# Sharing the low-part weight split of the k and v projections between VectorE and GpSimd

A Trainium2 kernel in raw Bass, reviewed for correctness before it was run.

## The reference

~~~python
import math
import jax, jax.numpy as jnp
from jax import lax
import numpy as np
D_MODEL = 1024
BATCH = 1
SEQ = 256
DEPTH = 2
N_A_LAYERS = DEPTH // 2
N_B_LAYERS = DEPTH - N_A_LAYERS
HEAD_DIM = 64
RWKV_HEADS = D_MODEL // HEAD_DIM
DECAY_LORA = 64
AAA_LORA = 64
GATE_LORA = 160
ATTN_HEADS = D_MODEL // HEAD_DIM
KV_HEADS = 4
GROUP = ATTN_HEADS // KV_HEADS
WINDOW = 128
BLOCK = 128
D_FF = 2816
CONV_WIDTH = 3
RMS_EPS = 1e-6
GN_EPS = 64e-5
NEG_INF = -1e30
def rms_norm(x, g):
    xf = x.astype(jnp.float32)
    y = xf * lax.rsqrt(jnp.mean(xf * xf, axis=-1, keepdims=True) + RMS_EPS)
    return (y * g.astype(jnp.float32)).astype(x.dtype)
def conv_ffn(x, w_up, conv_w, conv_b, w_down):
    h = x @ w_up
    c = h.shape[-1]
    h = lax.conv_general_dilated(
        h, conv_w[:, None, :].astype(h.dtype), window_strides=(1,),
        padding=[(CONV_WIDTH - 1, 0)], dimension_numbers=('NWC', 'WIO', 'NWC'),
        feature_group_count=c) + conv_b
    a, u = jnp.split(h, 2, axis=-1)
    return (jax.nn.gelu(a, approximate=True) * u) @ w_down
def rwkv7_time_mix(x, mu, w_rkv, w_decay0, w_decay1, w_decay2, a0, a1, a2, g1, g2,
                   k_k, k_a, r_k, gn_g, gn_b, w_o):
    B, T, D = x.shape
    H, N = RWKV_HEADS, HEAD_DIM
    f32 = jnp.float32
    xx = jnp.pad(x, ((0, 0), (1, 0), (0, 0)))[:, :-1] - x
    xr, xw, xk, xv, xa, xg = [x + xx * mu[i] for i in range(6)]
    r = xr @ w_rkv[0]
    k = xk @ w_rkv[1]
    v = xv @ w_rkv[2]
    w = -jax.nn.softplus(-(w_decay0 + jnp.tanh(xw @ w_decay1) @ w_decay2)) - 0.5
    a = jax.nn.sigmoid(a0 + (xa @ a1) @ a2)
    g = jax.nn.sigmoid(xg @ g1) @ g2
    heads = lambda z: z.reshape(B, T, H, N).astype(f32)
    kk = heads(k * k_k)
    kk = kk * lax.rsqrt(jnp.maximum(jnp.sum(kk * kk, axis=-1, keepdims=True), 1e-24))
    k = k * (1 + (a - 1) * k_a)
    r_h, k_h, v_h, a_h = heads(r), heads(k), heads(v), heads(a)
    decay = jnp.exp(-jnp.exp(heads(w)))
    vec_a, vec_b = -kk, kk * a_h
    def step(S, inp):
        r_t, d_t, k_t, v_t, a_t, b_t = inp
        sa = jnp.einsum('bhij,bhj->bhi', S, a_t)
        S = (S * d_t[:, :, None, :] + sa[..., None] * b_t[:, :, None, :]
             + v_t[..., None] * k_t[:, :, None, :])
        return S, jnp.einsum('bhij,bhj->bhi', S, r_t)
    seq_first = lambda z: jnp.moveaxis(z, 1, 0)
    state0 = jnp.zeros((B, H, N, N), f32)
    _, y = lax.scan(step, state0, tuple(seq_first(z) for z in (r_h, decay, k_h, v_h, vec_a, vec_b)))
    y = jnp.moveaxis(y, 0, 1)
    mean = jnp.mean(y, axis=-1, keepdims=True)
    var = jnp.mean(jnp.square(y - mean), axis=-1, keepdims=True)
    y = ((y - mean) * lax.rsqrt(var + GN_EPS)).reshape(B, T, D)
    y = y * gn_g.astype(f32) + gn_b.astype(f32)
    bonus = jnp.sum(r_h * k_h * r_k.astype(f32), axis=-1, keepdims=True) * v_h
    y = y + bonus.reshape(B, T, D)
    return (y * g.astype(f32)).astype(x.dtype) @ w_o
def shared_kv(h, kv_g, w_kv):
    B, T, _ = h.shape
    kv = rms_norm(h, kv_g) @ w_kv
    k, v = jnp.split(kv, 2, axis=-1)
    return k.reshape(B, T, KV_HEADS, HEAD_DIM), v.reshape(B, T, KV_HEADS, HEAD_DIM)
def swa_sink_attention(x, k, v, w_q, sinks, w_o):
    B, T, D = x.shape
    nb = T // BLOCK
    q = (x @ w_q).reshape(B, nb, BLOCK, KV_HEADS, GROUP, HEAD_DIM)
    def band(z):
        zp = jnp.pad(z, ((0, 0), (BLOCK, 0), (0, 0), (0, 0))).reshape(B, nb + 1, BLOCK, KV_HEADS, HEAD_DIM)
        return jnp.concatenate([zp[:, :-1], zp[:, 1:]], axis=2)
    kb, vb = band(k), band(v)
    s = jnp.einsum('bnqhgd,bnkhd->bnhgqk', q, kb).astype(jnp.float32) * (HEAD_DIM ** -0.5)
    q_pos = jnp.arange(BLOCK)[:, None]
    k_pos = jnp.arange(2 * BLOCK)[None, :] - BLOCK
    rel = q_pos - k_pos
    in_window = (rel >= 0) & (rel < WINDOW)
    blk = jnp.arange(nb)[:, None, None]
    mask = in_window[None] & ((blk > 0) | (k_pos[None] >= 0))
    s = jnp.where(mask[None, :, None, None], s, NEG_INF)
    sk = sinks.astype(jnp.float32).reshape(1, 1, KV_HEADS, GROUP, 1, 1)
    m = jnp.maximum(jnp.max(s, axis=-1, keepdims=True), sk)
    p = jnp.exp(s - m)
    denom = jnp.sum(p, axis=-1, keepdims=True) + jnp.exp(sk - m)
    o = jnp.einsum('bnhgqk,bnkhd->bnqhgd', (p / denom).astype(vb.dtype), vb)
    return o.reshape(B, T, ATTN_HEADS * HEAD_DIM) @ w_o
def first_inputs(seed: int = 0) -> dict:
    key = jax.random.key(seed)
    ks = jax.random.split(key, 27)
    nrm = lambda k, shape, scale: jax.random.normal(k, shape, jnp.float32) * scale
    D, NA, NB = D_MODEL, N_A_LAYERS, N_B_LAYERS
    return {
        'x': nrm(ks[0], (BATCH, SEQ, D), 1.0),
        'norm_g': 1.0 + nrm(ks[1], (DEPTH, 4, D), 0.05),
        'mu': jax.random.uniform(ks[2], (NA, 6, D), jnp.float32),
        'w_rkv': nrm(ks[3], (NA, 3, D, D), D ** -0.5),
        'w_decay0': jax.random.uniform(ks[4], (NA, D), jnp.float32, -6.5, -1.5),
        'w_decay1': nrm(ks[5], (NA, D, DECAY_LORA), D ** -0.5),
        'w_decay2': nrm(ks[6], (NA, DECAY_LORA, D), 0.1 * DECAY_LORA ** -0.5),
        'a0': nrm(ks[7], (NA, D), 0.1),
        'a1': nrm(ks[8], (NA, D, AAA_LORA), D ** -0.5),
        'a2': nrm(ks[9], (NA, AAA_LORA, D), 0.5 * AAA_LORA ** -0.5),
        'g1': nrm(ks[10], (NA, D, GATE_LORA), D ** -0.5),
        'g2': nrm(ks[11], (NA, GATE_LORA, D), GATE_LORA ** -0.5),
        'k_k': 0.85 + nrm(ks[12], (NA, D), 0.05),
        'k_a': 1.0 + nrm(ks[13], (NA, D), 0.05),
        'r_k': nrm(ks[14], (NA, RWKV_HEADS, HEAD_DIM), 0.1),
        'gn_g': 1.0 + nrm(ks[15], (NA, D), 0.05),
        'gn_b': nrm(ks[16], (NA, D), 0.01),
        'w_o_rwkv': nrm(ks[17], (NA, D, D), D ** -0.5),
        'kv_g': 1.0 + nrm(ks[18], (D,), 0.05),
        'w_kv': nrm(ks[19], (D, 2 * KV_HEADS * HEAD_DIM), D ** -0.5),
        'w_q': nrm(ks[20], (NB, D, ATTN_HEADS * HEAD_DIM), D ** -0.5),
        'sinks': nrm(ks[21], (NB, ATTN_HEADS), 0.5),
        'w_o_attn': nrm(ks[22], (NB, ATTN_HEADS * HEAD_DIM, D), (ATTN_HEADS * HEAD_DIM) ** -0.5),
        'w_up': nrm(ks[23], (DEPTH, D, 2 * D_FF), D ** -0.5),
        'conv_w': nrm(ks[24], (DEPTH, CONV_WIDTH, 2 * D_FF), CONV_WIDTH ** -0.5),
        'conv_b': nrm(ks[25], (DEPTH, 2 * D_FF), 0.01),
        'w_down': nrm(ks[26], (DEPTH, D_FF, D), D_FF ** -0.5),
    }
def first_block(x, norm_g, mu, w_rkv, w_decay0, w_decay1, w_decay2, a0, a1, a2, g1, g2,
              k_k, k_a, r_k, gn_g, gn_b, w_o_rwkv, kv_g, w_kv, w_q, sinks, w_o_attn,
              w_up, conv_w, conv_b, w_down):
    k_sh = v_sh = None
    for l in range(DEPTH):
        h = rms_norm(x, norm_g[l, 0])
        if l < N_A_LAYERS:
            i = l
            h = rwkv7_time_mix(h, mu[i], w_rkv[i], w_decay0[i], w_decay1[i], w_decay2[i],
                               a0[i], a1[i], a2[i], g1[i], g2[i], k_k[i], k_a[i], r_k[i],
                               gn_g[i], gn_b[i], w_o_rwkv[i])
        else:
            j = l - N_A_LAYERS
            h = swa_sink_attention(h, k_sh, v_sh, w_q[j], sinks[j], w_o_attn[j])
        x = x + rms_norm(h, norm_g[l, 1])
        h = conv_ffn(rms_norm(x, norm_g[l, 2]), w_up[l], conv_w[l], conv_b[l], w_down[l])
        x = x + rms_norm(h, norm_g[l, 3])
        if l == N_A_LAYERS - 1:
            k_sh, v_sh = shared_kv(x, kv_g, w_kv)
    return x
N_MIXERS = 2
CHUNK = 128
GMLP_WIDTH = 2 * D_MODEL
GMLP_GROUPS = 8
GMLP_GROUP_DIM = GMLP_WIDTH // GMLP_GROUPS
FOX_HEAD_DIM = 64
FOX_HEADS = D_MODEL // FOX_HEAD_DIM
FOX_WIDTH = FOX_HEADS * FOX_HEAD_DIM
Q_BLOCK = 128
D_FF_2 = 4 * D_MODEL
N_GMLP = (DEPTH + 1) // 2
N_FOX = DEPTH // 2
LN_EPS = 1e-5
def rms_norm_2(x, g):
    xf = x.astype(jnp.float32)
    y = xf * lax.rsqrt(jnp.mean(xf * xf, axis=-1, keepdims=True) + RMS_EPS)
    return (y * g.astype(jnp.float32)).astype(x.dtype)
def layer_norm(x, g, b):
    xf = x.astype(jnp.float32)
    mu = jnp.mean(xf, axis=-1, keepdims=True)
    xc = xf - mu
    var = jnp.mean(xc * xc, axis=-1, keepdims=True)
    y = xc * lax.rsqrt(var + LN_EPS) * g.astype(jnp.float32) + b.astype(jnp.float32)
    return y.astype(x.dtype)
def gmlp_mixer(h, w_in, ln_g, ln_b, w_s, b_s, w_out):
    B, S, _ = h.shape
    z = jax.nn.gelu(h @ w_in)
    u, v = jnp.split(z, 2, axis=-1)
    v = layer_norm(v, ln_g, ln_b)
    v = v.reshape(B, S // CHUNK, CHUNK, GMLP_GROUPS, GMLP_GROUP_DIM)
    causal = jnp.tril(jnp.ones((CHUNK, CHUNK), dtype=bool))
    w = jnp.where(causal[None], w_s, jnp.zeros((), w_s.dtype))
    s = jnp.einsum('gts,bnsgc->bntgc', w, v) + b_s.T[None, None, :, :, None]
    out = u * s.reshape(B, S, GMLP_WIDTH)
    return out @ w_out
def fox_mixer(h, w_in, b_f, q_g, k_g, w_out):
    B, S, _ = h.shape
    W, H, Dh = FOX_WIDTH, FOX_HEADS, FOX_HEAD_DIM
    p = h @ w_in
    q, k, v, gate, f_logit = jnp.split(p, [W, 2 * W, 3 * W, 4 * W], axis=-1)
    q = rms_norm_2(q.reshape(B, S, H, Dh), q_g).transpose(0, 2, 1, 3)
    k = rms_norm_2(k.reshape(B, S, H, Dh), k_g).transpose(0, 2, 1, 3)
    v = v.reshape(B, S, H, Dh).transpose(0, 2, 1, 3)
    log_f = jax.nn.log_sigmoid((f_logit + b_f).astype(jnp.float32))
    c = jnp.cumsum(log_f, axis=1).transpose(0, 2, 1)
    scale = Dh ** -0.5
    outs = []
    for i in range(S // Q_BLOCK):
        q0 = i * Q_BLOCK
        kend = q0 + Q_BLOCK
        qb = q[:, :, q0:kend]
        kb = k[:, :, :kend]
        vb = v[:, :, :kend]
        logits = jnp.einsum('bhtd,bhsd->bhts', qb, kb).astype(jnp.float32) * scale
        logits = logits + c[:, :, q0:kend, None] - c[:, :, None, :kend]
        t_idx = q0 + jnp.arange(Q_BLOCK)[:, None]
        s_idx = jnp.arange(kend)[None, :]
        logits = jnp.where(t_idx >= s_idx, logits, -jnp.inf)
        probs = jax.nn.softmax(logits, axis=-1).astype(vb.dtype)
        outs.append(jnp.einsum('bhts,bhsd->bhtd', probs, vb))
    o = jnp.concatenate(outs, axis=2).transpose(0, 2, 1, 3).reshape(B, S, W)
    o = o * jax.nn.sigmoid(gate)
    return o @ w_out
def sqrelu_mlp(h, w1, w2):
    return jnp.square(jax.nn.relu(h @ w1)) @ w2
def second_inputs(seed: int = 0) -> dict:
    key = jax.random.key(seed)
    ks = jax.random.split(key, 20)
    f32 = jnp.float32
    D, E, G, W, H, Dh = D_MODEL, GMLP_WIDTH, GMLP_GROUPS, FOX_WIDTH, FOX_HEADS, FOX_HEAD_DIM
    nrm = lambda k, shape, s: jax.random.normal(k, shape, f32) * s
    x = nrm(ks[0], (BATCH, SEQ, D), 1.0)
    gmlp_w_in = nrm(ks[1], (N_GMLP, D, 2 * E), D ** -0.5)
    gmlp_ln_g = 1.0 + nrm(ks[2], (N_GMLP, E), 0.02)
    gmlp_ln_b = nrm(ks[3], (N_GMLP, E), 0.02)
    gmlp_w_s = nrm(ks[4], (N_GMLP, G, CHUNK, CHUNK), CHUNK ** -0.5)
    gmlp_b_s = 1.0 + nrm(ks[5], (N_GMLP, G, CHUNK), 0.1)
    gmlp_w_out = nrm(ks[6], (N_GMLP, E, D), E ** -0.5)
    fox_w_in = nrm(ks[7], (N_FOX, D, 4 * W + H), D ** -0.5)
    fox_b_f = jnp.linspace(0.0, 4.0, H, dtype=f32)[None, :] + nrm(ks[8], (N_FOX, H), 0.1)
    fox_q_g = 1.0 + nrm(ks[9], (N_FOX, Dh), 0.02)
    fox_k_g = 1.0 + nrm(ks[10], (N_FOX, Dh), 0.02)
    fox_w_out = nrm(ks[11], (N_FOX, W, D), W ** -0.5)
    mix_norm_g = 1.0 + nrm(ks[12], (DEPTH, D), 0.02)
    mlp_norm_g = 1.0 + nrm(ks[13], (DEPTH, D), 0.02)
    mlp_w1 = nrm(ks[14], (DEPTH, D, D_FF_2), D ** -0.5)
    mlp_w2 = nrm(ks[15], (DEPTH, D_FF_2, D), D_FF_2 ** -0.5)
    return {"x": x, "gmlp_w_in": gmlp_w_in, "gmlp_ln_g": gmlp_ln_g, "gmlp_ln_b": gmlp_ln_b,
            "gmlp_w_s": gmlp_w_s, "gmlp_b_s": gmlp_b_s, "gmlp_w_out": gmlp_w_out,
            "fox_w_in": fox_w_in, "fox_b_f": fox_b_f, "fox_q_g": fox_q_g, "fox_k_g": fox_k_g,
            "fox_w_out": fox_w_out, "mix_norm_g": mix_norm_g, "mlp_norm_g": mlp_norm_g,
            "mlp_w1": mlp_w1, "mlp_w2": mlp_w2}
def second_block(x, gmlp_w_in, gmlp_ln_g, gmlp_ln_b, gmlp_w_s, gmlp_b_s, gmlp_w_out,
              fox_w_in, fox_b_f, fox_q_g, fox_k_g, fox_w_out,
              mix_norm_g, mlp_norm_g, mlp_w1, mlp_w2):
    for i in range(DEPTH):
        h = rms_norm_2(x, mix_norm_g[i])
        j = i // N_MIXERS
        if i % N_MIXERS == 0:
            x = x + gmlp_mixer(h, gmlp_w_in[j], gmlp_ln_g[j], gmlp_ln_b[j],
                               gmlp_w_s[j], gmlp_b_s[j], gmlp_w_out[j])
        else:
            x = x + fox_mixer(h, fox_w_in[j], fox_b_f[j], fox_q_g[j], fox_k_g[j], fox_w_out[j])
        h = rms_norm_2(x, mlp_norm_g[i])
        x = x + sqrelu_mlp(h, mlp_w1[i], mlp_w2[i])
    return x
def setup_inputs(seed=0):
    out = dict(first_inputs(seed))
    for name, value in second_inputs(seed + 1).items():
        if name != "x":
            out[name + "_2"] = value
    return out
def reference(
    x, norm_g, mu, w_rkv, w_decay0, w_decay1, w_decay2, a0, a1, a2, g1, g2, k_k, k_a, r_k, gn_g,
    gn_b, w_o_rwkv, kv_g, w_kv, w_q, sinks, w_o_attn, w_up, conv_w, conv_b, w_down, gmlp_w_in_2,
    gmlp_ln_g_2, gmlp_ln_b_2, gmlp_w_s_2, gmlp_b_s_2, gmlp_w_out_2, fox_w_in_2, fox_b_f_2,
    fox_q_g_2, fox_k_g_2, fox_w_out_2, mix_norm_g_2, mlp_norm_g_2, mlp_w1_2, mlp_w2_2,
):
    x = first_block(
        x, norm_g, mu, w_rkv, w_decay0, w_decay1, w_decay2, a0, a1, a2, g1, g2, k_k, k_a, r_k,
        gn_g, gn_b, w_o_rwkv, kv_g, w_kv, w_q, sinks, w_o_attn, w_up, conv_w, conv_b, w_down,
    )
    return second_block(
        x, gmlp_w_in_2, gmlp_ln_g_2, gmlp_ln_b_2, gmlp_w_s_2, gmlp_b_s_2, gmlp_w_out_2,
        fox_w_in_2, fox_b_f_2, fox_q_g_2, fox_k_g_2, fox_w_out_2, mix_norm_g_2, mlp_norm_g_2,
        mlp_w1_2, mlp_w2_2,
    )
_drawn_inputs = setup_inputs
def setup_inputs(seed=0):
    import zlib
    import numpy as np
    out = dict(_drawn_inputs(seed))
    spreads = {}
    factors = {'w_decay1': 8.0,
     'w_decay2': 8.0,
     'sinks': 5.565,
     'conv_b': 3.408,
     'gmlp_ln_g_2': 8.0,
     'gmlp_ln_b_2': 8.0,
     'fox_q_g_2': 30.947,
     'fox_k_g_2': 33.54,
     'mix_norm_g_2': 5.824,
     'mlp_norm_g_2': 3.805}
    for name, (base, spread) in spreads.items():
        noise = np.random.default_rng([zlib.crc32(name.encode()), seed]).standard_normal(out[name].shape)
        drawn = base * np.exp(spread * noise) if base else spread * noise
        out[name] = __import__('jax').numpy.asarray(drawn.astype(out[name].dtype))
    for name, factor in factors.items():
        out[name] = (out[name] * factor).astype(out[name].dtype)
    return out
~~~

## The kernel before

This version passed the check below.

Parts that the change does not touch are left out, as marked.

~~~python
from contextlib import ExitStack
import concourse.bass as bass
from concourse import mybir
ACT = mybir.ActivationFunctionType
ALU = mybir.AluOpType
F32 = mybir.dt.float32
F32R = mybir.dt.float32r
AXX = mybir.AxisListType.X
P = 128
T = 256
NT = T // P
D = 1024
NF = D // P
H = 16
HD = 64
FF1 = 2816
NP1 = FF1 // 256
NP2 = 4096 // 256
NPG = 2048 // 256
KAPPA = 0.6065306597126334
RMS_EPS, GN_EPS, LN_EPS = 1e-6, 64e-5, 1e-5
RAW, RING = 6, 3
SCALE = HD ** -0.5
V_NORM, V_MU, V_KVG, V_FQ, V_FK = 0, 64, 200, 208, 209
V_W0, V_A0, V_KK, V_KA, V_RK, V_MIX, V_MLP = 128, 136, 144, 152, 160, 168, 184
V_CW, V_CB, V_SPARE = 256, 520, 608
S_R, S_K, S_A, S_W, S_H, S_X, S_MA, S_MB = 0, 2048, 4096, 6144, 8192, 10248, 12296, 14344
SCRATCH = 16392
C_A, C_B, C_G, C_H, C_U = 0, 512, 1024, 1536, 2048
W_Q, W_KZ, W_KD, W_V = 2048, 4096, 6144, 7168
AT_S, AT_PT, AT_ST = 12288, 13440, 14208
AT_MASK, AT_SINK, AT_SNEG = 14368, 14752, 14768
F_QZ, F_KZ, F_V, F_G, F_WF, F_BF, F_WP = 0, 4096, 8192, 10240, 15776, 15904, 15905
F_CUM, F_T1, F_T2 = 12288, 12544, 12800
EXTRA_AT = 8192
G_V, G_W, G_BS, G_LG, G_LB, G_U = 2048, 6144, 7168, 8192, 10240, 12288
def weight_stream(A):
# ... lines 38 to 60 left out
    phase("v", [d(rkv[2], 256 * q) for q in range(4)])
    phase("kept", [("KEPT",), ("KEPT",)])
    phase("o", [d(A["w_o_rwkv"][0], 256 * q) for q in range(4)])
    def ffn(l):
# ... lines 65 to 98 left out
def build(nc, A, out):
    slots, at = weight_stream(A)
    special = [n for n, s in enumerate(slots) if s[0] in ("L1A", "L1G", "L2", "G2", "KEPT")]
    def unit0(n):
        return 2 * (n - sum(s < n for s in special))
    unit_slot = [(n, j) for n in range(len(slots)) if n not in special for j in range(2)]
    stages = core_stages()
    stage_no = {s: k for k, s in enumerate(stages)}
    with ExitStack() as ctx:
        def sb(name, shape, dt=F32):
            return ctx.enter_context(nc.sbuf_tensor(name, shape, dt))
        def sem(name):
            return ctx.enter_context(nc.semaphore(name))
        x_sb = sb("x_sb", [P, NT, D])
        xs = sb("xs", [P, NT, D])
        raw = sb("raw", [P, RAW, 2048])
        uhi = sb("uhi", [P, RING, 1024], F32R)
        ulo = sb("ulo", [P, RING, 1024], F32R)
        xn = sb("xn", [P, NF, 2, T], F32R)
        xn_hi, xn_lo = xn[:, :, 0, :], xn[:, :, 1, :]
# ... lines 119 to 136 left out
        ps = ctx.enter_context(nc.psum_tensor("ps", [P, 4096], F32))
# ... lines 138 to 157 left out
        VEC_ROWS = (112, 82, 128, 128, 96)
# ... lines 159 to 165 left out
        YG = gb[:, 0:2, :]
        gate_kept = raw[:, at["kept"] % RAW, :].rearrange("p (n c) -> p n c", c=D)
        bonus_kept = raw[:, (at["kept"] + 1) % RAW, :].rearrange("p (n c) -> p n c", c=D)
        S0 = S(S_W, 512).rearrange("p (f i) -> p f i", i=HD)
        def by_head(ap):
# ... lines 171 to 173 left out
        CORE_SLOT = {"AdT": 0, "A2T": 0, "A4T": 0, "A8T": 0, "Ad": 1, "Y2": 1, "A2": 2, "Xn": 2, "LT": 2,
# ... lines 175 to 198 left out
        CORE_MM = {"a2": (("AdT", "Ad"),), "a4": (("A2T", "A2"), ("A2T", "Y0")), "a8": (("A4", "A4T"), ("A4T", "Y1")),
                   "x": (("A8T", "Y2"),), "l": (("AoT", "Xn"),), "lz": (("LT", "Z"),),
                   "lw": (("LT", "Z1"),), "z2": (("LT", "Z2"),)}
        TURNED = (0, 0, 4, 0, 4, 4, 0, 0)
        O_SPLITS = [("a2", 0, 1), ("a4", 0, 0), ("a8", 0, 0), ("a8", 0, 1)]
        CORE_NEED = {"a4": ["a2"], "a8": ["a4"], "x": ["a8"], "l": ["x", "sb"], "lz": ["l"], "lw": ["lz"], "z2": ["lw"],
                     "rv": ["sk"], "yk": ["sk"]}
        CORE_TI = {"a4": "a2", "a8": "a4", "lz": "x"}
        CORE_BANKS = {"rs": 1, "u": 1, "sv": 1, "bonus": 1, "kn": 1, "y": 0, "ys": 0, "yk": 0, "a2": 1, "x": 1, "l": 1, "lz": 1, "lw": 1, "z2": 1}
# ... lines 208 to 230 left out
        head_cols = xs[:, 0, 0:T].rearrange("p (f c) -> p f c", c=32)
        head_rows = xs[:, 1, :].rearrange("p (f c) -> p f c", c=P)
        k_squares = gb[:, 0:2, :].rearrange("p g (f t) -> p (g f) t", t=T)
        def swa_kz(g, u):
            return S(W_KZ).rearrange("p (g u t) -> p g u t", u=2, t=T)[:, g, u, :]
        def fox_z(off):
            return S(off, 4096).rearrange("p (f u t) -> p f u t", u=2, t=T)
        def att_P(h):
            return S(AT_S + 384 * (h % 3), 384)
        def att_PT(h):
            return S(AT_PT + 384 * (h % 2), 384)
        def hid(buf, k):
            return buf[:, 2 * k:2 * k + 2, :]
        def ffn_buf(q):
            return 2 if q == NP1 - 1 else q % 2
        landed = [sem(f"landed{i}") for i in range(RAW)]
        hi_done = sem("hi_done")
        lo_done = sem("lo_done")
        unit_done = sem("unit_done")
        x_in = [sem(f"x_in{n}") for n in range(NT)]
        gains_in = sem("gains_in")
        consts_in = sem("consts_in")
        gb_in = [sem(f"gb_in{i}") for i in range(3)]
        built = sem("built")
        heads_built = sem("heads_built")
        pool_step = sem("pool_step")
        vec_ps = sem("vec_ps")
        vec_done = sem("vec_done")
        x_ready = sem("x_ready")
        x_tok = sem("x_tok")
        half_ps = sem("half_ps")
        x_part = sem("x_part")
        xsq_done = sem("xsq_done")
        xroot_done = sem("xroot_done")
        xscale_done = sem("xscale_done")
        spread_ps = sem("spread_ps")
        spread_done = sem("spread_done")
# ... lines 268 to 367 left out
        O_EARLY = [at["o"], at["o"] + 1]
        O_PIECES = [at["o"] + 2, at["o"] + 3]
        def slot_of(m):
            return unit_slot[m]
        def n_dmas(n):
# ... lines 373 to 377 left out
        def landed_at(n):
            return 16 * sum(n_dmas(k) for k in range(n % RAW, n + 1, RAW))
        def kind(n):
            return "D" if slots[n][0] in ("D", "DK") else "U"
        def raw_unit(n, j):
            r = raw[:, n % RAW, :]
            if n in O_EARLY:
# ... lines 385 to 388 left out
        O_AHEAD = [unit0(at["o"]) + RING, unit0(at["o"]) + RING + 1]
        EXTRA_FROM = {"ffn0": unit0(at["ffn0"]) + 1, "gd": unit0(at["gd"]) + 3, "fo": unit0(at["fo"]) + 5}
        EXTRA_TO = {"ffn0": unit0(at["gv"]) + 4, "gd": unit0(at["fk"]) + 4, "fo": len(unit_slot)}
        LAST_EXTRA = (unit0(at["ao"]), unit0(at["ffn1"]))
        GD_THIRD = unit0(at["gd"]) + 11
# ... lines 394 to 403 left out
        HOME = [home(m) for m in range(len(unit_slot))]
        BEFORE = [max([k for k in range(m) if HOME[k] == HOME[m]], default=None) for m in range(len(unit_slot))]
        def ring_of(m):
            kind_, e = HOME[m]
            if kind_ == "ring":
                return uhi[:, e, :], ulo[:, e, :]
            if kind_ == "extra":
                return more[:, e, 0, :], more[:, e, 1, :]
            return [b[:, 4 * e:4 * e + 4, :].rearrange("p f t -> p (f t)") for b in (xm_hi, xm_lo)]
        def extra_free(act, m):
            if m == EXTRA_FROM["ffn0"]:
                act.wait_ge(y_done, 4)
                act.wait_ge(lo_done, unit0(at["o"]) + 4)
            if m == LAST_EXTRA[1] + 1:
                act.wait_ge(att_on, 4)
# ... lines 419 to 422 left out
            if m == EXTRA_FROM["fo"]:
                act.wait_ge(att_on, 8)
        def ring_unit(buf, m, n):
            r = ring_of(m)[0 if buf is uhi else 1]
            return r if kind(n) == "D" else r.rearrange("p (k c) -> p k c", c=128)
        def split_hi(act, m, i=None):
            if m >= len(unit_slot):
                return
            n, j = slot_of(m)
            k, u = (0, 0) if i is None else (16 * i, 12 * i)
            if n in O_EARLY:
                act.wait_ge(o_in[O_EARLY.index(n)], 16)
            else:
                act.wait_ge(landed[n % RAW], k + landed_at(n))
            if i is None:
                extra_free(act, m)
                if BEFORE[m] is not None:
                    act.wait_ge(unit_done, BEFORE[m] + 1)
            else:
                act.wait_ge(unit_done, u + m - 5)
            nc.scalar.activation(ring_unit(uhi, m, n), raw_unit(n, j), ACT.Copy).then_inc(hi_done, 1)
        def split_lo(dve, m, i=None):
            if m >= len(unit_slot):
                return
            n, j = slot_of(m)
            u = 0 if i is None else 12 * i
            dve.wait_ge(hi_done, u + m + 1)
            nc.vector.tensor_tensor(ring_unit(ulo, m, n), raw_unit(n, j),
                                    ring_unit(uhi, m, n).bitcast(F32), ALU.subtract).then_inc(lo_done, 1)
        FFN_TAIL = ((8, ((56, 57), (57, 58), (58, 60))), (9, ((60, 61), (61, 62), (62, 64))),
                    (10, ((64, 65), (65, 66), (66, 70))))
        MLP_TAIL = ((12, (54, 58)), (13, (58, 60)), (14, (60, 62)), (15, (62, 68)))
        def split_all(split, eng, m0, units):
            for k in range(*units):
                split(eng, m0 + k)
            return m0 + units[1]
        def mm(o, l, r, start, stop):
            return nc.tensor.matmul(o, l, r, start=start, stop=stop, skip_group_check=True)
        def u_unit(pe, m, o, mhi, mlo, i=None):
            u = 0 if i is None else 12 * i
            pe.wait_ge(lo_done, u + m + 1)
            for k in range(NF):
                wh, wl = (b[:, 128 * k:128 * k + 128] for b in ring_of(m))
                mm(o, wh, mhi[:, k, :], k == 0, False)
                mm(o, wh, mlo[:, k, :], False, False)
                last = mm(o, wl, mhi[:, k, :], False, k == NF - 1)
            return last.then_inc(unit_done, 1)
        def u_unit_wide(pe, m, o):
            pe.wait_ge(lo_done, m + 1)
            for k in range(NF):
                wh, wl = (b[:, 128 * k:128 * k + 128] for b in ring_of(m))
                mm(o, wh, xn[:, k, :, :].rearrange("p h t -> p (h t)"), k == 0, k == NF - 1)
                last = mm(o[:, 0:T], wl, xn_hi[:, k, :], False, k == NF - 1)
            return last.then_inc(unit_done, 1)
        def u_units_first(pe, m, outs, mhi, mlo, n0, hi_split, lo_split, halfway=None, low_outs=None):
            low_outs = low_outs or outs
            w = [[b.rearrange("p (k c) -> p k c", c=128) for b in ring_of(m + j)] for j in range(2)]
            for k in range(NF):
                if k == NF // 2 and halfway is not None:
                    halfway()
                pe.wait_ge(hi_split, n0 + k + 1)
                if k == 0:
                    pe.wait_ge(lo_done, m + 1)
                mm(outs[0], w[0][0][:, k, :], mhi[:, k, :], k == 0, False)
                mm(outs[0], w[0][1][:, k, :], mhi[:, k, :], False, False)
                if k == 0:
                    pe.wait_ge(hi_done, m + 2)
                mm(outs[1], w[1][0][:, k, :], mhi[:, k, :], low_outs is not outs and k == 0, False)
                if halfway is not None:
                    if k == 0:
                        pe.wait_ge(lo_done, m + 2)
                    mm(outs[1], w[1][1][:, k, :], mhi[:, k, :], False, False)
            if halfway is None:
                pe.wait_ge(lo_done, m + 2)
                for k in range(NF):
                    mm(outs[1], w[1][1][:, k, :], mhi[:, k, :], False, False)
            for j in range(2):
                for k in range(NF):
                    if j == 0:
                        pe.wait_ge(lo_split, n0 + k + 1)
                    last = mm(low_outs[j], w[j][0][:, k, :], mlo[:, k, :], False, k == NF - 1)
                last.then_inc(unit_done, 1)
        def d_unit(pe, m, lhi, llo, first, final, i=None, base=0, n0=None, n=None):
            u = 0 if i is None else 12 * i
            pe.wait_ge(lo_done, u + m + 1)
            wh, wl = ring_of(m)
            if n0 is not None:
                pe.wait_ge(xhi_done, n0)
            for tok in range(NT):
                t = slice(P * tok, P * tok + P)
                for half in range(2):
                    c = slice(512 * half, 512 * half + 512)
                    if tok == 1 and half == 1 and n is not None:
                        pe.wait_ge(x_ready, n)
                    mm(acc(tok, half, base), lhi[:, t], wh[:, c], first, False)
                    mm(acc(tok, half, base), lhi[:, t], wl[:, c], False, False)
                if n0 is None:
                    for half in range(2):
                        c = slice(512 * half, 512 * half + 512)
                        last = mm(acc(tok, half, base), llo[:, t], wh[:, c], False, final)
            if n0 is not None:
                pe.wait_ge(xlo_done, n0)
                for tok in range(NT):
                    t = slice(P * tok, P * tok + P)
# ... lines 527 to 530 left out
        XS_PIECES = [(0, 0), (0, 2), (1, 0), (1, 1), (1, 2)]
        def d_last_pair(pe, m, lhi, llo, base=0, beside=None):
# ... lines 533 to 538 left out
            for half in range(2):
                for j in range(2):
                    if half == 0:
                        pe.wait_ge(lo_done, m + j + 1)
                    last = products(0, j, half, j == 1)
                last.then_inc(half_ps, 1)
# ... lines 545 to 562 left out
        block = ctx.enter_context(nc.Block())
        @block.sync
        def _(sp):
            for n in range(NT):
                sp.dma_start(x_sb[:, n, :], A["x"][0][P * n:P * n + P, :]).then_inc(x_in[n], 16)
            def load(n, i=None):
                s = slots[n]
                if s[0] == "KEPT":
                    return
                if n >= RAW:
                    o = n - RAW
                    if o in special:
                        sp.wait_ge(*[(lora_ps, 2), (lora2_ps, 4), (lora_ps, 4), (gate_ps, 2), (y_done, 4),
                                      (y_done, 4)][special.index(o)])
                        if slots[o][0] == "L2":
                            sp.wait_ge(lora2a_ps, 4)
                    else:
                        sp.wait_ge(lo_done, (0 if i is None else 12 * i) + unit0(o) + 2)
                    if n in O_EARLY:
                        e = O_EARLY.index(n)
                        sp.wait_ge((ksum_done, ops_done)[e], 1)
                        sp.dma_start(S((S_X, S_MB)[e]).rearrange("p (t c) -> p t c", c=1024),
                                     s[1][s[2]:s[2] + 256, s[3]:s[3] + 1024].rearrange("(t p) c -> p t c", p=P))\
                            .then_inc(o_in[e], 16)
                        return
                    if n in O_PIECES:
                        for g in range(2):
                            k = stage_no[("z2", 1, g)]
                            for b, use in zip(ring_bank[k], ring_use[k]):
                                sp.wait_ge(moved[b], use)
                        for q in range(4):
                            late = stage_no[("z2", 1, 1)] + 2 * (4 * O_PIECES.index(n) + q) + 2
                            sp.wait_ge(core_ps, min(late, len(stages)))
                            c = slice(256 * q, 256 * q + 256)
                            sp.dma_start(raw[:, n % RAW, :].rearrange("p (t c) -> p t c", c=1024)[:, :, c],
                                         s[1][s[2]:s[2] + 256, c].rearrange("(t p) c -> p t c", p=P))\
                                .then_inc(landed[n % RAW], 16)
# ... lines 600 to 605 left out
                if s[0] == "U":
                    sp.dma_start(dst.rearrange("p (k c) -> p k c", c=256),
                                 s[1].rearrange("(k p) c -> p k c", p=P)[:, :, bass.ds(s[2] + step, 256)])\
                        .then_inc(done, 16)
                elif s[0] == "D":
                    src = s[1][bass.ds(s[2] + step, 256), s[3]:s[3] + 1024]
                    sp.dma_start(dst.rearrange("p (t c) -> p t c", c=1024), src.rearrange("(t p) c -> p t c", p=P))\
                        .then_inc(done, 16)
                elif s[0] == "DK":
                    sp.dma_start(dst.rearrange("p (t c) -> p t c", c=512),
                                 s[1][s[2]:s[2] + 512, :].rearrange("(t p) c -> p t c", p=P)).then_inc(done, 16)
                elif s[0] == "L1A":
                    v = dst[:, 0:1024].rearrange("p (k c) -> p k c", c=128)
                    for j, w in enumerate((A["w_decay1"], A["a1"])):
                        sp.dma_start(v[:, :, 64 * j:64 * j + 64], w[0].rearrange("(k p) c -> p k c", p=P))\
                            .then_inc(done, 16)
                elif s[0] == "L1G":
                    sp.dma_start(dst[:, 0:1280].rearrange("p (k c) -> p k c", c=160),
                                 A["g1"][0].rearrange("(k p) c -> p k c", p=P)).then_inc(done, 16)
                elif s[0] == "L2":
                    sp.dma_start(dst[0:64, 0:1024], A["w_decay2"][0]).then_inc(done, 16)
                    sp.dma_start(dst[64:128, 0:1024], A["a2"][0]).then_inc(done, 16)
                elif s[0] == "G2":
                    sp.dma_start(dst[:, 0:1024], A["g2"][0][0:128, :]).then_inc(done, 16)
                    for i in range(4):
                        c = 512 * (i % 2)
                        sp.dma_start(dst[32 * i:32 * i + 32, 1024:1536], A["g2"][0][128:160, c:c + 512])\
                            .then_inc(done, 16)
            def ffn_stream(n0, head, body_slots, iters, total):
                for n in range(n0, n0 + head):
                    load(n)
                with sp.Fori(0, iters) as i:
                    for n in range(n0 + head, n0 + head + body_slots):
                        load(n, i)
# ... lines 640 to 653 left out
            for n, s, v, c in ((0, x_tok, 8, slice(0, D)), (1, x_part, 16, slice(0, 512)), (1, x_ready, 8, slice(512, D))):
                sp.wait_ge(s, v)
                sp.dma_start(out[0][P * n:P * n + P, c], x_sb[:, n, c]).then_inc(out_done, 16)
            sp.wait_ge(out_done, 48)
        NCONST = 16
        stg = S(S_A, 640).rearrange("p (g c) -> p g c", c=P)
        @block.gpsimd
        def _(pool):
            steps = [0]
# ... lines 663 to 666 left out
            def keep(view, pattern, base, cm, op=ALU.is_ge, fill=0.0):
                step(nc.gpsimd.affine_select(out=view, in_=view, compare_op=op, fill=fill, base=base,
                                             pattern=pattern, channel_multiplier=cm))
            def head_selectors():
                nc.gpsimd.memset(head_cols, 1.0)
                nc.gpsimd.memset(rep, 0.0)
                step(nc.gpsimd.memset(head_rows, 1.0))
                for c in range(4):
                    keep(rep.rearrange("p (a b) -> p a b", b=32), [[0, 4], [-1, 32]], -32 * c, 1, ALU.not_equal, 1.0)
# ... lines 676 to 678 left out
                for i in range(4):
                    keep(head_rows[32 * i:32 * i + 32, 2 * i:2 * i + 2, :].rearrange("p e (u c) -> p e u c", c=HD),
                         [[-2, 2], [-1, 2], [0, HD]], 0, 1, ALU.is_equal)
            nc.gpsimd.memset(ident[:, :], 0.0)
            nc.gpsimd.memset(epsc[:, 0:1], RMS_EPS)
            nc.gpsimd.memset(epsc[:, 1:2], GN_EPS)
            nc.gpsimd.memset(epsc[:, 2:3], LN_EPS)
            nc.gpsimd.memset(epsc[:, 3:4], 0.0)
            step(nc.gpsimd.memset(hT[:, :, 0:1], 0.0))
            keep(ident[:, :], [[-1, P]], 0, 1, ALU.not_equal, 1.0)
            pool.sem_inc(built, 1)
            cw = A["conv_w"].rearrange("l j (f p) -> (l j f) p", p=P)
            rows = [(stg[0:8, 1, :], A["w_decay0"].rearrange("l (f p) -> (l f) p", p=P)),
# ... lines 692 to 703 left out
            for d_, s_ in rows:
                pool.dma_start(d_, s_).then_inc(consts_in, 16)
            nc.gpsimd.memset(ones[:, :], 1.0)
            nc.gpsimd.memset(bones[:, :], 0.0)
            blocks = gb[:, 0, 0:512].rearrange("p (k t) -> p k t", t=P)
            nc.gpsimd.memset(blocks, 1.0)
            step(nc.gpsimd.memset(gb[:, 1, 0:T], 1.0))
            nc.gpsimd.memset(gb[:, 1, 0:T].rearrange("p (c t) -> p c t", t=HD)[:, :, 0:1], 0.0)
            step(nc.gpsimd.memset(causal[:, :], 1.0))
            nc.gpsimd.memset(bones[0:64, 0:64], 1.0)
            step(nc.gpsimd.memset(bones[64:128, 64:128], 1.0))
            keep(causal[:, :], [[1, P]], 0, -1)
            for k in (0, 1):
                keep(blocks[:, k, :], [[1, P]], -1, -1)
            keep(blocks[:, 1, :].rearrange("p (b r) -> p b r", r=16), [[-16, 8], [0, 16]], 0, 1)
            keep(blocks[:, 2, :].rearrange("p (b r) -> p b r", r=16), [[16, 8], [0, 16]], -1, -1)
            for h in range(2):
                r = slice(64 * h, 64 * h + 64)
                nc.gpsimd.tensor_copy(tm[r, 0, :], causal[r, r])
                nc.gpsimd.tensor_copy(tm[r, 1:4, :], blocks[r, 0:3, r])
                last = nc.gpsimd.tensor_copy(tm[r, 4, :], ident[r, r])
            step(last)
            pool.sem_inc(built, 1)
            pool.wait_ge(tr_done, 4)
            head_selectors()
            pool.sem_inc(heads_built, 1)
            def row(dst, src, s):
                n = src.shape[-1]
                pool.dma_start(dst, src.to_broadcast([P, n])).then_inc(s, 16)
            g = A["norm_g"]
            row(gb[:, 2, :], A["gn_b"][0:1, :], gb_in[2])
            pool.wait_ge(gnb_done, 2)
            row(gb[:, 2, :], A["gn_g"][0:1, :], gb_in[2])
            pool.wait_ge(tr_done, 4 * 2)
            row(gb[:, 0, :], g[0, 1:2, :], gb_in[0])
            pool.wait_ge(x_ready, 1)
            row(gb[:, 1, :], g[0, 3:4, :], gb_in[1])
            row(gb[:, 0, :], g[1, 1:2, :], gb_in[0])
            row(gb[:, 2, :], g[1, 3:4, :], gb_in[2])
            pool.wait_ge(tr_done, 4 * 3)
            kz = S(W_KZ).rearrange("p (g u t) -> p g u t", u=2, t=T)
            step(nc.gpsimd.memset(kz[0:64, :, 1, :], 0.0))
            step(nc.gpsimd.memset(kz[64:128, :, 0, :], 0.0))
            pool.sem_inc(kz_built, 1)
            step(nc.gpsimd.memset(S(AT_MASK, 384), 0.0))
            for o in (0, 256):
                keep(S(AT_MASK + o, P), [[-1, P]], 0, 1, fill=-1e30)
            keep(S(AT_MASK + 128, P), [[1, P]], -1, -1, fill=-1e30)
            pool.dma_start(S(AT_SINK, H), A["sinks"][0:1, :].to_broadcast([P, H])).then_inc(aux_in, 16)
            pool.sem_inc(mask_done, 1)
            pool.wait_ge(x_ready, 3)
            pool.dma_start(S(G_W, 1024).rearrange("p (g s) -> p g s", s=P),
# ... lines 756 to 769 left out
            pool.wait_ge(aux_in, 16 * 8)
            nc.gpsimd.tensor_copy(S(F_WP, 128).rearrange("p (k u j) -> p k u j", u=2, j=8),
                                  S(F_WF, 128).rearrange("p (k j u) -> p k u j", u=2, j=8)).then_inc(wf_done, 1)
            pool.wait_ge(wf_done, 1)
            qz, kz = fox_z(F_QZ), fox_z(F_KZ)
            for z, fill in ((kz, 0.0), (qz, 1.0)):
                if fill:
                    pool.wait_ge(tr_done, 4 * 8)
                step(nc.gpsimd.memset(z[0:64, :, 1, :], fill))
                step(nc.gpsimd.memset(z[64:128, :, 0, :], fill))
            pool.sem_inc(kz_built, 1)
            step(nc.gpsimd.memset(S(AT_MASK, 384), 0.0))
            for o in (0, 256):
                keep(S(AT_MASK + o, P), [[-1, P]], 0, 1, fill=-3e38)
            pool.sem_inc(mask_done, 1)
            pool.wait_ge(cum_done, 1)
            for u in range(2):
# ... lines 787 to 789 left out
        def _(pe):
# ... lines 791 to 927 left out
            def core(name, i, g):
# ... lines 929 to 986 left out
                else:
# ... lines 988 to 1011 left out
                    else:
# ... lines 1013 to 1022 left out
                        for j in range(4 * g, 4 * g + 4):
                            for u in range(2):
# ... lines 1025 to 1027 left out
                                V, U = xs[hh, n, hc], core_u(n)[ho, i % 2, j, :]
# ... lines 1029 to 1062 left out
            for tok in range(NT):
# ... lines 1064 to 1068 left out
                for j in range(5):
                    if j % 4 == 0:
                        pe.wait_ge(xlo_done, 4 * tok + (4 if j else 2))
                    if tok == 0:
                        pe.wait_ge(lo_done, m + j + 1)
                    wh, wl = ring_of(m + j)
                    for half in range(2):
# ... lines 1076 to 1131 left out
            for e in range(4):
                pe.wait_ge(lo_done, m + e + 1)
                if e == 1:
                    norm_rest(2)
# ... lines 1136 to 1161 left out
            HALF_AT = ((15, 16), (16, 17))
# ... lines 1163 to 1359 left out
        def _(act):
# ... lines 1361 to 1370 left out
            A_ = nc.scalar.activation
# ... lines 1372 to 1476 left out
            act.wait_ge(lora_ps, 3)
            A_(tg0, bank(4, T), ACT.Sigmoid).then_inc(lora_done, 1)
            act.wait_ge(lora_ps, 4)
            A_(lh[:, :], bank(5, T), ACT.Copy).then_inc(gpart_done, 1)
            mixhi(3, S_K, xn_hi)
            act.wait_ge(lora_ps, 5)
            A_(tg1, bank(6, T), ACT.Sigmoid).then_inc(lora_done, 1)
            def decays():
                act.wait_ge(dd_done, 1)
                A_(S(S_X), S(S_MA), ACT.Exp, scale=-KAPPA)
                A_(eS, eS, ACT.Exp, scale=-KAPPA)
                act.wait_ge(dd_done, 2)
                A_(S(S_MB), S(S_MB), ACT.Exp, scale=-KAPPA)
            def decays_back():
                step(A_(S(S_MA), S(S_MA), ACT.Exp, scale=KAPPA))
                act.sem_inc(ee_done, 1)
            def gates():
                act.wait_ge(lo_done, unit0(at["kept"] - RAW) + 2)
                for tok in range(NT):
                    act.wait_ge(gate_ps, tok + 1)
                    A_(gate_kept[:, tok, :], acc(tok), ACT.Copy).then_inc(gate_done, 1)
            decays()
            decays_back()
            act.wait_ge(built, 2)
            act.wait_ge(mixlo_done, 2)
            proj("k", f3(S(S_K)), squares=k_squares, square_cols=V_KK, after={2: gates})
            warm(ACT.Sqrt)
            upto(19)
            act.wait_ge(ksum_done, 1)
            A_(k_norm, k_norm, ACT.Sqrt).then_inc(knorm_done, 1)
            upto(24)
            act.wait_ge(unit_done, 24)
            act.wait_ge(lo_done, unit0(at["kept"] + 1 - RAW) + 2)
            for tok in range(NT):
                A_(bonus_kept[:, tok, :], acc(tok), ACT.Copy).then_inc(v_done, 1)
            def gn_square(n):
                A_(S(S_MA, 1024), acc(n), ACT.Square).then_inc(ysq_done, 1)
            def gn_root(n):
                act.wait_ge(yvar_done, n + 1)
                A_(stat[:, 32:48], stat[:, 16:32], ACT.Sqrt, bias=epsc[:, 1:2], scale=1.0 / HD).then_inc(ystd_done, 1)
            def gated_hi(tok):
                for b in range(2):
                    act.wait_ge(tr_done, 4 + 2 * tok + b + 1)
                    A_(xn_hi[:, 4 * b:4 * b + 4, P * tok:P * tok + P],
                       bank(b).rearrange("p (f t) -> p f t", t=P), ACT.Copy).then_inc(xhi_done, 2)
            core_act = {"a2": ("A2",), "a4": ("A4",), "a8": ("A8T",), "l": ("LT",)}
            for k, (name, i, g) in enumerate(stages):
                if name not in (*core_act, "rv", "tok", "u", "bonus"):
                    continue
                if (name, i, g) == ("u", 2, 0):
                    gn_root(0)
                act.wait_ge(core_ps, k + 1)
                if name == "l":
                    act.wait_ge(ti_done, ti_stages.index(("x", i, g)) + 1)
                if name == "rv" and i == 0:
                    act.wait_ge(lo_done, unit0(at["o"]) + 2)
                if name == "tok" and i == 1:
                    act.wait_ge(lo_done, unit0(at["o"]) + 4)
                if name == "bonus":
                    A_(sm[:, 16:48], bank(ring_bank[k][0], 32), ACT.Copy).then_inc(bon_done, 1)
                    act.sem_inc(moved[ring_bank[k][0]], 1)
                    continue
                for q, b in enumerate(ring_bank[k]):
# ... lines 1540 to 1640 left out
            for tok in range(NT):
# ... lines 1642 to 1644 left out
                A_(S(W_V + 256 * tok, 256), bank(tok, 256, 256), ACT.Copy, scale=xscale(tok)).then_inc(v_done, 1)
                act.sem_inc(proj_done, 1)
                proj_q[0] += 1
            def swa_keys():
# ... lines 1649 to 1783 left out
            step(A_(z, z, ACT.Identity, bias=bf))
            act.sem_inc(flog_ev, 1)
            upto(mq + 2)
            head_squares(mk, 4)
# ... lines 1788 to 1819 left out
        def _(dve):
# ... lines 1821 to 1831 left out
            TT, TS, STT = nc.vector.tensor_tensor, nc.vector.tensor_scalar, nc.vector.scalar_tensor_tensor
# ... lines 1833 to 1855 left out
            def spread_out(k, n):
                dve.wait_ge(spread_ps, k)
                step(copy(tokscale[:, :], bank(3 + TURNED[n], T)))
                dve.sem_inc(spread_done, 1)
            def scaled(dst, src):
                return TT(f3(dst), f3(src), tokscale[:, :].unsqueeze(1).to_broadcast([P, 2, T]), ALU.mult)
            def split_x(s, g, hi=xn_hi, lo=xn_lo):
                for b in range(4):
                    dve.wait_ge(xhi_done, 8 * s + 2 * b + 2)
                    for f in range(2):
                        src, h, l = turned(s - (s > 2), 2 * b + f), hi[:, 2 * b + f, :].bitcast(F32), lo[:, 2 * b + f, :]
                        if g is None:
                            TT(l, src, h, ALU.subtract).then_inc(xlo_done, 1)
                        else:
                            STT(l, src, col(g + 2 * b + f), h, ALU.mult, ALU.subtract).then_inc(xlo_done, 1)
            def out_norm(n, nxt_units, k, row, loads, base=0):
                dve.wait_ge(gb_in[row], 16 * loads)
# ... lines 1873 to 1912 left out
            for b in range(4):
                dve.wait_ge(hT_done, 2 * b + 2)
                last = TT(f3(S(S_X))[:, 2 * b:2 * b + 2, :], hT[:, 2 * b:2 * b + 2, 0:T],
                          hT[:, 2 * b:2 * b + 2, 1:T + 1], ALU.subtract)
                last.then_inc(xx_done, 1)
            dve.wait_ge(xx_done, 4)
# ... lines 1919 to 1926 left out
            def mixlo(k, src, hi, lo):
                dve.wait_ge(mixhi_done, k)
                TT(lo[:, :, :], f3(S(src)), hi[:, :, :].bitcast(F32), ALU.subtract).then_inc(mixlo_done, 1)
            mix(0, S_W, rmix_done)
            for f in range(NF):
                if f % 4 == 0:
                    upto(f // 4 + 1)
                dve.wait_ge(rhi_done, f + 1)
                TT(xn_lo[:, f, :], f3(S(S_W))[:, f, :], xn_hi[:, f, :].bitcast(F32), ALU.subtract)\
                    .then_inc(rlo_done, 1)
            upto(3)
# ... lines 1938 to 1969 left out
            step(copy(gend, g4[:, :, :, 63]))
            step(TT(eS, gend[:, :, 0:3], gmid[:, :, 0:3], ALU.subtract))
            TT(eS, eS, gmid[:, :, 1:4], ALU.add)
            dve.wait_ge(mixlo_done, 1)
            TT(S(S_MA).rearrange("p (k t) -> p k t", t=HD), G4,
               sm[:, 48:80].unsqueeze(2).to_broadcast([P, 4 * NF, HD]), ALU.subtract).then_inc(dd_done, 1)
            dve.wait_ge(dd_done, 1)
            dve.wait_ge(lora_ps, 4)
# ... lines 1978 to 2015 left out
            dve.wait_ge(ops_done, 1)
            dve.wait_ge(lo_done, 24)
            def h16(ap):
                return ap.rearrange("p (h i) -> p h i", i=HD)
            def b16(ap):
                return ap.unsqueeze(2).to_broadcast([P, H, HD])
            def center(n):
# ... lines 2023 to 2027 left out
                step(TS(mean, mean, 1.0 / HD, None, ALU.mult))
                TT(h16(xs[:, n, :]), h16(v), b16(mean), ALU.subtract).then_inc(vc_done, 1)
            def bonus_times(n):
                if n == 0:
# ... lines 2032 to 2064 left out
            def gated_lo(tok, b):
                dve.wait_ge(xhi_done, 4 * tok + 2 * b + 2)
                c = slice(P * tok, P * tok + P)
                TT(xn_lo[:, 4 * b:4 * b + 4, c], bank(b).rearrange("p (f t) -> p f t", t=P),
                   xn_hi[:, 4 * b:4 * b + 4, c].bitcast(F32), ALU.subtract).then_inc(xlo_done, 2)
            def beside(stage):
                name, i, g = stage
# ... lines 2072 to 2237 left out
            def hid_lo(HP, buf, k):
                dve.wait_ge(hhi_done, k + HP + 1)
                TT(hid(xm_lo, buf), S(C_H, 512).rearrange("p (f t) -> p f t", t=T), hid(xm_hi, buf).bitcast(F32),
                   ALU.subtract).then_inc(hlo_done, 1)
            conv_ffn(0)
            out_norm(2, unit0(at["kvd"]), 1, 1, 1)
# ... lines 2244 to 2261 left out
            def attention(a, name, fox):
# ... lines 2263 to 2285 left out
                def half_lo(s):
                    for b in range(2):
                        dve.wait_ge(att_ohi, 4 * a + 2 * s + b + 1)
                        f = 4 * s + 2 * b
                        TT(xn_lo[:, f:f + 2, :], f3(bank(2 * s + b)), xn_hi[:, f:f + 2, :].bitcast(F32),
                           ALU.subtract).then_inc(att_olo, 1)
                if not fox:
                    step(TS(S(AT_SNEG, H), S(AT_SINK, H), -1.0, None, ALU.mult))
# ... lines 2294 to 2488 left out
_INS = ["x", "norm_g", "mu", "w_rkv", "w_decay0", "w_decay1", "w_decay2", "a0", "a1", "a2", "g1", "g2", "k_k", "k_a",
# ... lines 2490 to 2493 left out
def kernel(**inputs):
# ... lines 2495 to 2500 left out
    for name in _INS:
        a = _np.ascontiguousarray(inputs[name])
        arrays[f"in_{name}"] = a
        aps[name] = nc.dram_tensor(f"in_{name}", a.shape, _mybir.dt.from_np(a.dtype), kind="ExternalInput").ap()
    out = nc.dram_tensor("out_0", (1, 256, 1024), _mybir.dt.float32, kind="ExternalOutput").ap()
# ... lines 2506 to 2509 left out
~~~

## The change

Each weight unit is split into a rounded high part on ScalarE and a residual low part, which VectorE computes for every unit. The change gives the low part of five units of the k and v projections (9, 12, 15, 18 and 21) to GpSimd, which is otherwise waiting at that point, so VectorE has more time for the decay and mixing arithmetic. VectorE still counts those units on `lo_done`, so all later thresholds stay as they are. A new semaphore `pool_lo` tells TensorE, the weight loads and the ScalarE writers of the kept buffers when GpSimd's share is finished.

~~~diff
--- before.py
+++ after.py
@@ -245,8 +245,9 @@
             return 2 if q == NP1 - 1 else q % 2
         landed = [sem(f"landed{i}") for i in range(RAW)]
         hi_done = sem("hi_done")
         lo_done = sem("lo_done")
+        pool_lo = sem("pool_lo")
         unit_done = sem("unit_done")
         x_in = [sem(f"x_in{n}") for n in range(NT)]
         gains_in = sem("gains_in")
         consts_in = sem("consts_in")
@@ -440,10 +441,23 @@
                     act.wait_ge(unit_done, BEFORE[m] + 1)
             else:
                 act.wait_ge(unit_done, u + m - 5)
             nc.scalar.activation(ring_unit(uhi, m, n), raw_unit(n, j), ACT.Copy).then_inc(hi_done, 1)
+        POOL_UNITS = (9, 12, 15, 18, 21)
+        def wait_lo(eng, m):
+            n = sum(k <= m for k in POOL_UNITS)
+            if n and m < 24:
+                eng.wait_ge(pool_lo, n)
+        def pool_split(pool, m):
+            n, j = slot_of(m)
+            pool.wait_ge(hi_done, m + 1)
+            nc.gpsimd.tensor_tensor(ring_unit(ulo, m, n), raw_unit(n, j),
+                                    ring_unit(uhi, m, n).bitcast(F32), ALU.subtract).then_inc(pool_lo, 1)
         def split_lo(dve, m, i=None):
             if m >= len(unit_slot):
+                return
+            if m in POOL_UNITS:
+                dve.sem_inc(lo_done, 1)
                 return
             n, j = slot_of(m)
             u = 0 if i is None else 12 * i
             dve.wait_ge(hi_done, u + m + 1)
@@ -460,8 +474,10 @@
             return nc.tensor.matmul(o, l, r, start=start, stop=stop, skip_group_check=True)
         def u_unit(pe, m, o, mhi, mlo, i=None):
             u = 0 if i is None else 12 * i
             pe.wait_ge(lo_done, u + m + 1)
+            if i is None:
+                wait_lo(pe, m)
             for k in range(NF):
                 wh, wl = (b[:, 128 * k:128 * k + 128] for b in ring_of(m))
                 mm(o, wh, mhi[:, k, :], k == 0, False)
                 mm(o, wh, mlo[:, k, :], False, False)
@@ -504,8 +520,10 @@
                 last.then_inc(unit_done, 1)
         def d_unit(pe, m, lhi, llo, first, final, i=None, base=0, n0=None, n=None):
             u = 0 if i is None else 12 * i
             pe.wait_ge(lo_done, u + m + 1)
+            if i is None:
+                wait_lo(pe, m)
             wh, wl = ring_of(m)
             if n0 is not None:
                 pe.wait_ge(xhi_done, n0)
             for tok in range(NT):
@@ -577,8 +595,10 @@
                         if slots[o][0] == "L2":
                             sp.wait_ge(lora2a_ps, 4)
                     else:
                         sp.wait_ge(lo_done, (0 if i is None else 12 * i) + unit0(o) + 2)
+                        if i is None:
+                            wait_lo(sp, unit0(o) + 1)
                     if n in O_EARLY:
                         e = O_EARLY.index(n)
                         sp.wait_ge((ksum_done, ops_done)[e], 1)
                         sp.dma_start(S((S_X, S_MB)[e]).rearrange("p (t c) -> p t c", c=1024),
@@ -731,8 +751,10 @@
                 n = src.shape[-1]
                 pool.dma_start(dst, src.to_broadcast([P, n])).then_inc(s, 16)
             g = A["norm_g"]
             row(gb[:, 2, :], A["gn_b"][0:1, :], gb_in[2])
+            for m in POOL_UNITS:
+                pool_split(pool, m)
             pool.wait_ge(gnb_done, 2)
             row(gb[:, 2, :], A["gn_g"][0:1, :], gb_in[2])
             pool.wait_ge(tr_done, 4 * 2)
             row(gb[:, 0, :], g[0, 1:2, :], gb_in[0])
@@ -1491,8 +1513,9 @@
                 step(A_(S(S_MA), S(S_MA), ACT.Exp, scale=KAPPA))
                 act.sem_inc(ee_done, 1)
             def gates():
                 act.wait_ge(lo_done, unit0(at["kept"] - RAW) + 2)
+                wait_lo(act, unit0(at["kept"] - RAW) + 1)
                 for tok in range(NT):
                     act.wait_ge(gate_ps, tok + 1)
                     A_(gate_kept[:, tok, :], acc(tok), ACT.Copy).then_inc(gate_done, 1)
             decays()
@@ -1506,8 +1529,9 @@
             A_(k_norm, k_norm, ACT.Sqrt).then_inc(knorm_done, 1)
             upto(24)
             act.wait_ge(unit_done, 24)
             act.wait_ge(lo_done, unit0(at["kept"] + 1 - RAW) + 2)
+            wait_lo(act, unit0(at["kept"] + 1 - RAW) + 1)
             for tok in range(NT):
                 A_(bonus_kept[:, tok, :], acc(tok), ACT.Copy).then_inc(v_done, 1)
             def gn_square(n):
                 A_(S(S_MA, 1024), acc(n), ACT.Square).then_inc(ysq_done, 1)
~~~

## The check

The check is the build for the chip, then a run in the instruction-level simulator with its race detector on. The run must end, and the outputs must be finite and agree with the reference within bounds. The ways it can end:

A. it passes
B. a data race: two accesses to the same memory (SBUF, PSUM or DRAM) that nothing orders, a PSUM bank conflict among them
C. a semaphore race: a wait that different increments can meet, or an increment or clear that is not ordered with a wait and can change what the wait sees
D. deadlock or hang: instructions wait on each other for ever, whether the build finds the cycle, the simulator stops, or the run times out
E. NaN or inf turns up in an output or on the way
F. wrong values: finite, but they differ from the reference by more than the check allows
G. a read of memory that was never written or still holds another tile's data, or an access out of bounds
H. the build refuses the kernel: no space, an operand or instruction that the hardware rules do not allow, or a check of the builder such as low-precision accumulation
I. the chip stops the program with an error

## The review, before the run

**Which units.** r, k and v give 8 units each, so units 9, 12 and 15 belong to k, and 18 and 21 to v. `o` starts at 24, which matches `m < 24` in `wait_lo`. If ring homes are `m % 3`, all five use entry 0. The loop bodies start far above 24, so `if m in POOL_UNITS` cannot match there.

**Write and read of `ulo`.** GpSimd writes after `pool.wait_ge(hi_done, m + 1)`. ScalarE's high split of `m` had waited for `unit_done` of the entry's previous user, so the old low part has been consumed. In `u_unit` and `d_unit`, TensorE waits for `lo_done` and then `wait_lo(pe, m)`. For m = 9 that is `pool_lo >= 1`, for 12 it is 2, for 23 it is 5. Only GpSimd raises `pool_lo`, in order.

**Reuse of `uhi`.** ScalarE overwrites entry 0 for unit 12 after `unit_done >= 10`. That follows TensorE's wait on GpSimd, so GpSimd's read of `uhi` is over.

**Reuse of `raw`.** Loads wait on `lo_done` and then `wait_lo(sp, unit0(o) + 1)`, which covers both halves of the slot. The two kept buffers get the same wait on ScalarE. `landed` reaches GpSimd through `hi_done`.

**Unpatched waits.**
- `dve.wait_ge(lo_done, 24)` no longer proves that GpSimd has finished reading unit 21. Unit 23's high split only needs unit 20 consumed. If the recurrence stages write into those raw slots, another order is needed.
- ScalarE has `act.wait_ge(unit_done, 24)`, which follows TensorE's wait for all five. VectorE's later writes should follow `v_done`, behind TensorE's v units, or a stage's `core_ps`, behind its v units up to 22.
- `u_units_first` and `u_unit_wide` have no `wait_lo`. The first suits the r projection, whose operand arrives block by block. If the second served k, unit 9 would be read while GpSimd writes it. Its call sites are not visible.
- The waits `m + j + 1` and `m + e + 1` appear to concern units from 24 on.

**Semaphore order.** This place deserves the least trust. In the split sequence `dve.sem_inc(lo_done, 1)` stands directly behind the preceding unit's `tensor_tensor(...).then_inc(lo_done, 1)`. The Trainium skill's PSUM page says a sequencer-only increment can fire before earlier engine work completes. Were that modelled here, `lo_done` could reach 9 through units 0–7 plus unit 9's increment, while unit 8 is unfinished.

The passing version already has the same shape twice: `.then_inc(bon_done, 1)` followed by `act.sem_inc(moved[...], 1)`, and `.then_inc(v_done, 1)` followed by `act.sem_inc(proj_done, 1)`. Both release PSUM banks with no completion wait between. That suggests the increment is ordered behind earlier work on its engine, but other hidden waits could also cover those two places.

**Deadlock.** Before its splits GpSimd waits for `tr_done >= 4`, an early transpose, and its own steps. The splits then need only `hi_done`. ScalarE's wait in `gates()` concerns units whose high parts it had to issue already for the old `lo_done` wait. `gnb_done` and the later gain loads come after the splits and feed none of them.

**Operands and numerics.** No PSUM operand goes to GpSimd, which cannot access it. The views, dtypes and fp32 subtraction are those VectorE used. A refusal of the F32R output on GpSimd is possible but nothing shown suggests it. Slower GpSimd work affects only time.

**Initial contents.** Every element of `ulo` is written before the patched consumers read it.

Chances: A 0.58, B 0.13, C 0.14, D 0.04, E 0.01, F 0.02, G 0.01, H 0.06, I 0.01.

Forecast: A

## The result

The version failed with a semaphore race.

~~~text
SemaphoreRace: DVE (I-12035) increments semaphore 107:lo_done from 9 to 10 and is not ordered after PE (I-959)'s wait for it >= 7, which can be met by DVE (I-12013) (incremented it to 7) and also by this update: on hardware the wait may pass after either.
~~~

## The repair

A later version passed the same check. Against the failing version:

~~~diff
--- before.py
+++ after.py
@@ -450,18 +450,20 @@
         def pool_split(pool, m):
             n, j = slot_of(m)
             pool.wait_ge(hi_done, m + 1)
             nc.gpsimd.tensor_tensor(ring_unit(ulo, m, n), raw_unit(n, j),
                                     ring_unit(uhi, m, n).bitcast(F32), ALU.subtract).then_inc(pool_lo, 1)
         def split_lo(dve, m, i=None):
             if m >= len(unit_slot):
                 return
             if m in POOL_UNITS:
+                dve.wait_ge(hi_done, m + 1)
+                dve.wait_ge(lo_done, m)
                 dve.sem_inc(lo_done, 1)
                 return
             n, j = slot_of(m)
             u = 0 if i is None else 12 * i
             dve.wait_ge(hi_done, u + m + 1)
             nc.vector.tensor_tensor(ring_unit(ulo, m, n), raw_unit(n, j),
                                     ring_unit(uhi, m, n).bitcast(F32), ALU.subtract).then_inc(lo_done, 1)
         FFN_TAIL = ((8, ((56, 57), (57, 58), (58, 60))), (9, ((60, 61), (61, 62), (62, 64))),
                     (10, ((64, 65), (65, 66), (66, 70))))
~~~

## Why

The fault is in the new branch of `split_lo`:

`if m in POOL_UNITS:`
`dve.sem_inc(lo_done, 1)`
`return`

Before the change, every printed increment of `lo_done` rode on a VectorE instruction, `nc.vector.tensor_tensor(...).then_inc(lo_done, 1)`, after `dve.wait_ge(hi_done, u + m + 1)`. The branch alters both things. The increment is now a bare `sem_inc`, attached to no subtraction. The early return also stands above the `hi_done` wait, so that wait is skipped.

Count the increments. Units 0 to 8 give one each, so the step from 9 to 10 belongs to unit 9, the first entry of `POOL_UNITS`. The step to 7 is unit 6's subtraction. The wait for at least 7 is TensorE's `lo_done` wait for unit 6.

The last `hi_done` wait in the split sequence before the bare increment is unit 8's, for 9. Take ring homes as m modulo 3; `home` is left out, but the message fits. ScalarE's high split of unit 8 then waits for `unit_done >= 6`. That comes after TensorE used unit 5, and so after TensorE's wait for 6. Nothing in this chain places unit 9's increment after the wait for 7, and 7 is the threshold reported.

The bare increment need not follow the completion of the subtractions already issued. With units 0 to 5 counted and unit 6 unfinished, 6 + 1 = 7. The wait may therefore pass after unit 6's subtraction or after unit 9's bare increment, which is what the message says. In the same way 7 + 1 would meet a wait for 8.

The passing version supports this reading. On the same ring assumption, this chain did not put the increments of units 7 and 8 behind TensorE's wait for 7 either. They were accepted, probably because they are completions of one engine's instructions. The checker's exact rule is not printed.

The repair adds two lines before the `sem_inc`.

- `dve.wait_ge(lo_done, m)` holds the increment until all m earlier increments have landed. For unit 9 the count is already 9, so the step to 10 cannot stand in for a missing 7, 8 or 9. It is a real cure, because a threshold again means that every earlier VectorE split is complete.
- `dve.wait_ge(hi_done, m + 1)` restores the dropped edge. For unit 9 it needs the high split of unit 9, hence `unit_done >= 7`, hence TensorE past its wait for 7. By this arithmetic it covers 7 but not 8 or 9, so alone it looks insufficient. It also makes `lo_done >= m + 1` imply again that the high part exists.

The two lines ran only together. Whether the `lo_done` wait alone would pass is not run. Nothing in `pool_split`, `wait_lo` or the placement on GpSimd changed, so `pool_lo` had no part in this failure.

## On a chip

Yes, harm is possible: the Trainium skill's PSUM page says that a sequencer-only increment can fire once earlier work is dispatched, not completed. TensorE could then pass its `lo_done` wait and multiply by an entry of `ulo` that VectorE has not finished writing, giving wrong numbers without an error. This rests on that page and the code; no chip run is shown.

## The review in hindsight

The review singled out the right line and built the right sum, units 0 to 7 plus unit 9's increment making 9 while unit 8 is unfinished. It then chose A, with 0.14 on C.

The step that went wrong is "That suggests the increment is ordered behind earlier work on its engine". It took two passing places as evidence about the checker. In those places the bare increments go to `moved[...]` and `proj_done`, while the engine instruction raises `bon_done` or `v_done`. The review itself allowed that other waits might cover them. In the change, `lo_done` is raised by `then_inc` and by `sem_inc`, and its thresholds are compared with the sum.

It also did not note that the early return stands above `dve.wait_ge(hi_done, u + m + 1)`. Following that dropped wait back through `unit_done` to TensorE's wait for 7, on the ring assumption, could have pointed to the reported pair before any run.

## What to carry to other kernels

When work moves to another engine and its old counter is kept in step by a bare `sem_inc`, check that the increment waits for the earlier engine increments of that counter. Otherwise it can meet a lower threshold in place of an unfinished one. An early return also drops every wait below it, so list the orders those waits carried and restore them. A bare increment that passes on one semaphore does not show that mixing it with completion increments on another is safe.
